# A change to a kernel

A Trainium2 kernel in Tile. Each change is traced through the code before it is run; then its result is given, and at the end why.

## The inputs

From the reference program:

~~~python
D_MODEL = 1024
BATCH = 1
SEQ = 1024
DEPTH = 2
GRID_W = 64
CTX_LEN = 256
N_EVEN = (DEPTH + 1) // 2
N_ODD = DEPTH // 2
EPS = 1e-6
ROPE_THETA = 10000.0
Q_BLOCK = 128
MOD_STD = 0.5
D_RNN = D_MODEL // 2
LRU_BLOCKS = 8
LRU_BS = D_RNN // LRU_BLOCKS
LRU_CONV_W = 4
LRU_PAD = (1, 2)
RG_C = 8.0
LRU_A_MIN = 0.9
LRU_A_MAX = 0.999
MLA_HEADS = 8
MLA_NOPE = 64
MLA_ROPE = 32
MLA_V = (D_MODEL - D_RNN) // MLA_HEADS
MLA_Q_RANK = 3 * D_MODEL // 8
MLA_KV_RANK = D_MODEL // 4
IN_AB = 2 * D_RNN + MLA_Q_RANK + MLA_KV_RANK + MLA_ROPE
DIFF_HEADS = 8
DIFF_DH = D_MODEL // (2 * DIFF_HEADS)
IN_C = 3 * D_MODEL
D_FF = 2816
FFN_CONV_W = 3
FFN_PAD = (1, 1)
kernel_name = 'hybrid_rglru_mla_diffattn_convffn_dit'
~~~

The reference program's inputs, by name, type and shape:

~~~text
x: float32 [1, 1024, 1024]
c: float32 [1, 1024]
ctx: float32 [1, 256, 1024]
c_ctx: float32 [1024]
w_mod: float32 [2, 1024, 6144]
b_mod: float32 [2, 6144]
g_norm1: float32 [2, 1024]
g_norm2: float32 [2, 1024]
w_in_ab: float32 [1, 1024, 1696]
lru_conv_w: float32 [1, 4, 512]
lru_conv_b: float32 [1, 512]
lru_gate_w: float32 [1, 2, 2, 8, 64, 64]
lru_gate_b: float32 [1, 2, 2, 512]
lru_lambda: float32 [1, 2, 512]
mla_g_q: float32 [1, 384]
mla_g_kv: float32 [1, 256]
mla_w_uq: float32 [1, 384, 768]
mla_w_ukv: float32 [1, 256, 1024]
mla_gq_nope: float32 [1, 64]
mla_gk_nope: float32 [1, 64]
mla_gq_rope: float32 [1, 32]
mla_gk_rope: float32 [1, 32]
w_out_ab: float32 [1, 1024, 1024]
w_in_c: float32 [1, 1024, 3072]
diff_gq: float32 [1, 64]
diff_gk: float32 [1, 64]
diff_lam: float32 [1, 4, 64]
diff_g_out: float32 [1, 128]
w_out_c: float32 [1, 1024, 1024]
ffn_w_up: float32 [2, 1024, 5632]
ffn_conv_w: float32 [2, 3, 2816]
ffn_conv_b: float32 [2, 2816]
ffn_w_down: float32 [2, 2816, 1024]
~~~

## The kernel

This version passes the check below. Parts that the changes do not touch are left out, as marked.

~~~python
import math
from contextlib import ExitStack
import numpy as np
import concourse.bass as bass
import concourse.bacc as bacc
import concourse.tile as tile
from concourse import mybir
from concourse.masks import make_identity
from concourse.bass_utils import run_bass_kernel_spmd
F32 = mybir.dt.float32
F32R = mybir.dt.float32r
AF = mybir.ActivationFunctionType
ALU = mybir.AluOpType
AX = mybir.AxisListType
MUL, ADD, SUB = ALU.mult, ALU.add, ALU.subtract
P = 128
D = 1024
KT = D // P
SEQ, CTX = 1024, 256
NTX, NTC = SEQ // P, CTX // P
NT = NTX + NTC
TOK = SEQ + CTX
EPS = 1e-6
DFF = 2816
NF = DFF // P
ORDER0 = """lc:2 T2a:2 na:1 f2a:2 Saa:0 T0b:2 T1b:2 Sba:0 T2b:2 mb:1 f0b:2 Sca:0 f1b:2 T0a:1 f2b:2 rc:1 eb:1 f0a:1 nc:1 ma:0 ea:0
ha:2 rb:1 V0:3 V1:3 Sab:0 o:3 la:2 Vc:3 Sc:0 T1a:1 Tc:1 hb:2 f1a:1 ra:0 mc:0 lb:2 Scb:0 Sbb:0 oc:3 hc:1 nb:1 ec:0"""
# ... lines 28 to 34 stand in the diff
for _name, _w in (
    ("c", 8), ("cc", 8), ("g1", 16), ("g2", 16), ("lcw", 16), ("lcb", 4),
    ("lgb", 16), ("lam", 8), ("gq", 3), ("gkv", 2), ("gqn", 1), ("gkn", 1),
    ("gout", 1), ("fcw", 2 * 3 * NF), ("fcb", 2 * NF),
):
    COLS[_name] = (_n, _w)
    _n += _w
NCOL = _n
class K:
    def __init__(self, tc, io):
# ... lines 45 to 60 left out
    def unit(self, src, pool=None, bufs=4, heng="p", leng="v"):
        n = src.shape[-1]
        size = 1024 if pool is None else n
        raw = self.W.tile([P, 1024], F32, tag="wr", bufs=3, name="wr")
        self.nc.sync.dma_start(raw[:, :n], src)
        pool = pool or self.W
        hi = pool.tile([P, size], F32R, tag="wh", bufs=bufs, name="wh")
        lo = pool.tile([P, size], F32R, tag="wl", bufs=bufs, name="wl")
        self.round_to(heng, hi[:, :n], raw[:, :n])
        self.rest(leng, lo[:, :n], raw[:, :n], hi[:, :n])
# ... lines 71 to 76 left out
    def rstd(self, pool, ms, n, p=P, eng="p"):
# ... lines 78 to 84 left out
            nc.vector.reciprocal(y, t)
        nc.vector.tensor_mul(t, y, y)
        nc.vector.tensor_mul(t, t, ms)
        nc.vector.tensor_scalar(t, t, -0.5, 1.5, op0=MUL, op1=ADD)
        nc.vector.tensor_mul(y, y, t)
        return y
    def col(self, name, i=0, n=1):
        o, w = COLS[name]
        assert i + n <= w
        return self.cols[:, o + i:o + i + n]
# ... lines 95 to 110 stand in the diff
            for c in range(2):
                nc.sync.dma_start(self.garow[l, which // 3, c][:, (ch % 2) * 512:(ch % 2 + 1) * 512], rows[c:c + 1, :])
        else:
            for j in range(4):
                nc.tensor.transpose(ps[:, 1, 2 * j:2 * j + 2], rows[:, j * P:(j + 1) * P], self.ident[0:2, 0:2])
            nc.vector.tensor_copy(self.mcol[l][:, 4 * ch:4 * ch + 4, :],
                                  ps[:, 1, 0:8].rearrange("p (a b) -> p a b", b=2))
    def mod_chunk_dve(self, pool, l, ch, nctx):
        nc, io = self.nc, self.io
        if pool is self.W:
            both = pool.tile([P, 1024], F32, tag="wh", bufs=4, name="macc")
            acc = [both[:, c * 512:(c + 1) * 512] for c in range(2)]
        else:
            acc = [pool.tile([P, 512], F32, tag=f"macc{c}", bufs=1, name="macc") for c in range(nctx)]
        for c in range(nctx):
            nc.gpsimd.memset(acc[c], 0.0)
            nc.sync.dma_start(acc[c][0:1, :], io["b_mod"][l:l + 1, ch * 512:(ch + 1) * 512])
        for u in range(4):
            raw = self.W.tile([P, 1024], F32, tag="wr", bufs=3, name="wr")
            nc.sync.dma_start(raw, io["w_mod"][l, ch, u])
            for kk in range(2):
                for c in range(nctx):
                    nc.vector.scalar_tensor_tensor(acc[c], raw[:, kk * 512:(kk + 1) * 512],
                                                   self.sc[:, 2 * u + kk, c:c + 1], acc[c], op0=MUL, op1=ADD)
        which = ch // 2
        ps = self.PS.tile([P, 2, 512], F32, tag="p2", bufs=4, name="modps")
        for c in range(nctx):
            if which in (2, 5):
                nc.tensor.matmul(ps[0:1, c, :], self.ones[:, 0:1], acc[c], start=True, stop=True)
                rows = self.S.tile([2, 512], F32, tag="mrow", bufs=1, name="mrow")
                nc.vector.tensor_copy(rows[0:1, :], ps[0:1, c, :])
                nc.sync.dma_start(self.garow[l, which // 3, c][:, (ch % 2) * 512:(ch % 2 + 1) * 512], rows[0:1, :])
            else:
                for j in range(4):
# ... lines 145 to 150 stand in the diff
        o = 24 * half
        self.nc.vector.scalar_tensor_tensor(a, self.mcol[l][:, o + 8:o + 16, c], 1.0,
                                            self.col("g1" if half == 0 else "g2", 8 * l, 8), op0=ADD, op1=MUL)
        self.nc.vector.tensor_copy(b, self.mcol[l][:, o:o + 8, c])
        return a, b
    def ga(self, pool, l, half, c, tag):
        t = pool.tile([P, D], F32, tag=tag, name="ga")
        self.nc.sync.dma_start(t, self.garow[l, half, c].to_broadcast([P, D]))
        return t
    def normV(self, pool, xt, AB, v, n=P, out=None):
        nc = self.nc
        A, B = AB
        xn = xt if out is None else out
        ps = self.PS.tile([P, 2, 512], F32, tag="p2", bufs=4, name="ntp")
        psv = ps.rearrange("p a (b c) -> p (a b) c", c=P)
        ss = pool.tile([P, 1], F32, tag="ss", bufs=4, name="ss")
# ... lines 167 to 177 stand in the diff
        self.split(v, uh[:, :, c0:c0 + P], ul[:, :, c0:c0 + P])
    def split(self, x, hi, lo):
        self.nc.scalar.copy(hi, x)
        self.rest("v", lo, x, hi)
    def lru_prep(self):
        nc, S = self.nc, self.S
        lam = self.col("lam", 0, 8)
        def t(nm):
            return S.tile([P, 8], F32, tag="lp_" + nm, name=nm)
# ... lines 187 to 190 left out
        nc.vector.tensor_scalar(z, e, 2.0, None, op0=ADD)
# ... lines 192 to 194 left out
        n = 21
        nc.vector.memset(s, 1.0 / n)
        for k in range(n - 2, 0, -2):
            nc.vector.tensor_mul(s, s, z2)
            nc.vector.tensor_scalar(s, s, 1.0 / k, None, op0=ADD)
        nc.vector.tensor_mul(s, s, z)
        nc.vector.tensor_scalar(ng, ng, 0.0, None, op0=ALU.max)
        nc.vector.scalar_tensor_tensor(s, s, 2.0, ng, op0=MUL, op1=ADD)
        self.sp8 = self.C.tile([P, 8], F32, tag="sp8", name="sp8")
# ... lines 204 to 211 stand in the diff
            for s, e in ((0, SEQ), (SEQ, TOK)):
                o0, o1 = (s - sh, e) if sh < 0 else (s, e - sh)
                nc.vector.scalar_tensor_tensor(xc[:, o0:o1], xr[:, o0 + sh:o1 + sh], self.col("lcw", 4 * f + tap),
                                               xc[:, o0:o1], op0=MUL, op1=ADD)
        xh = L.tile([P, TOK], F32R, tag="xh", name="xh")
        xl = L.tile([P, TOK], F32R, tag="xl", name="xl")
        self.round_to("p", xh, xc)
        self.rest("v", xl, xc, xh)
        gh, gl = self.unit(self.io["gate_w"][f], pool=L, bufs=1)
        H = []
        for d in range(2):
            gates = []
            for g in range(2):
# ... lines 225 to 237 stand in the diff
            a = L.tile([P, TOK], F32, tag="a", name="a")
            nc.scalar.activation(a, r, AF.Exp, scale=self.sp8[:, j:j + 1])
            nc.scalar.activation(r, r, AF.Tanh, scale=self.sp4[:, j:j + 1])
            nc.scalar.activation(r, r, AF.Sqrt)
            nc.gpsimd.tensor_tensor(i, i, xc, op=MUL)
            nc.vector.scalar_tensor_tensor(r, a, 1.0, r, op0=ADD, op1=MUL)
            nc.vector.tensor_mul(i, i, r)
            h = L.tile([P, TOK], F32, tag=f"h{d}", name="h")
            if d == 0:
                nc.vector.tensor_tensor_scan(h[:, SEQ:], a[:, SEQ:], i[:, SEQ:], 0.0, MUL, ADD)
                nc.vector.tensor_tensor_scan(h[:, :SEQ], a[:, :SEQ], i[:, :SEQ], h[:, TOK - 1:TOK], MUL, ADD)
            else:
                def rv(t, s, e):
                    return t[:, s:e][:, ::-1]
                nc.vector.tensor_tensor_scan(rv(h, SEQ, TOK), rv(a, SEQ, TOK), rv(i, SEQ, TOK), 0.0, MUL, ADD)
                nc.vector.tensor_tensor_scan(rv(h, 0, SEQ), rv(a, 0, SEQ), rv(i, 0, SEQ), h[:, SEQ:SEQ + 1], MUL, ADD)
            H.append(h)
        nc.vector.tensor_add(H[0], H[0], H[1])
        nc.vector.tensor_mul(H[0], H[0], gel)
        nc.sync.dma_start(self.y_d[f], H[0])
    def rope(self, pool, src, Ct, St, dst, H, half, eng):
        nc = self.nc
        w = 4 * half
        A = pool.tile([P, H, w], F32, tag="ropeA", bufs=2, name="ropeA")
        B = pool.tile([P, H, w], F32, tag="ropeB", bufs=2, name="ropeB")
        bc = [P, H, w]
        eng.tensor_tensor(A, src, Ct.unsqueeze(1).to_broadcast(bc), op=MUL)
        eng.tensor_tensor(B, src, St.unsqueeze(1).to_broadcast(bc), op=MUL)
        def halves(t, x):
            return t[:, :, x * 2 * half:(x + 1) * 2 * half].rearrange("p h (y n) -> p h y n", y=2)
        for x in range(2):
            eng.tensor_tensor(halves(dst, x), halves(A, x), halves(B, x)[:, :, ::-1, :], op=ADD)
    def evacT(self, hi, lo, ps, scale):
        nc = self.nc
        if scale is None:
            nc.scalar.copy(hi, ps)
            self.rest("v", lo, ps, hi)
        else:
            nc.scalar.activation(hi, ps, AF.Copy, scale=scale)
            nc.vector.scalar_tensor_tensor(lo, ps, scale, hi.bitcast(F32), op0=MUL, op1=SUB)
    def layer0_front(self):
        nc, io, tc = self.nc, self.io, self.tc
        with ExitStack() as st:
            with ExitStack() as st1:
                U = self.sb(st1, "u0")
                u = [[U.tile([P, KT, n], F32R, tag=f"u{x}{i}", name="u") for x in range(2)]
# ... lines 284 to 287 left out
                with ExitStack() as st2:
                    F = self.sb(st2, "front0")
                    for ch in (2, 3, 0, 1):
                        self.mod_chunk_pe(F, 0, ch)
                    AB = [self.mod_finish(0, 0, c) for c in range(2)]
# ... lines 293 to 296 left out
                    def norm(t):
                        vs[t] = F.tile([P, KT, P], F32, tag="v", bufs=2, name="v")
                        self.normV(F, xs[t], AB[t >= NTX], vs[t])
                    self.staggered(range(NT), (load, 0), (norm, 1), (lambda t: self.split(vs[t], *ut(t)), 2))
                self.lru_prep()
                L = self.sb(st, "lru", side="right")
                latents = self.latents(L, ut)
                def proj(f):
                    w = self.unit(io["w_in_fm"][f])
                    pa = self.PS.tile([P, 2, 512], F32, tag="p2", bufs=4, name="xpa")
                    pb = self.PS.tile([P, 2, 512], F32, tag="p2", bufs=4, name="xpb")
                    for i, o in enumerate((pa[:, 0, :], pa[:, 1, :], pb[:, 0, :256])):
                        for k in range(KT):
                            self.mm3(o, [x[:, k * P:(k + 1) * P] for x in w],
                                     [x[:, k, :] for x in u[i]], k == 0, k == KT - 1)
                    return pa.rearrange("p a b -> p (a b)"), pb[:, 0, :256]
# ... lines 313 to 335 stand in the diff
        parts = (("w_in_q", 384, 2, "gq", 0, 3), ("w_in_kv", 288, 3, "gkv", 3, 2))
        def product(item):
            j, t = item
            _, n, per, _, _, _ = parts[j]
            ps = pss[item] = self.PS.tile([P, 2, 512], F32, tag="p2", bufs=4, name="latp")
            for k in range(KT):
                o = (k % per) * n
                self.mm3(ps[:, 0, :n], [x[:, k, :] for x in ut(t)], [x[:, o:o + n] for x in weights[k // per]],
                         k == 0, k == KT - 1)
        def finish(item):
            j, t = item
            _, n, _, gain, k0, nk = parts[j]
            ps = pss.pop(item)
            xn = L.tile([P, 384], F32, tag="lxn", bufs=2, name="xn")
            ss = L.tile([P, 2], F32, tag="lss", bufs=4, name="ss")
            segs = [(0, nk * P)] + ([(nk * P, 32)] if j else [])
            for i, (c, w) in enumerate(segs):
                nc.scalar.activation(xn[:, c:c + w], ps[:, 0, c:c + w], AF.Square, scale=w ** -0.5,
                                     accum_out=ss[:, i:i + 1])
            m = len(segs)
            nc.vector.tensor_scalar(ss[:, :m], ss[:, :m], EPS, None, op0=ADD)
            r = self.rstd(L, ss[:, :m], m)
            for i, (c, w) in enumerate(segs):
                nc.vector.tensor_scalar(xn[:, c:c + w], ps[:, 0, c:c + w], r[:, i:i + 1], None, op0=MUL)
            if j:
                nc.sync.dma_start(self.kr_d[t], xn[:, nk * P:nk * P + 32])
            o = L.tile([P, 2, 3, P], F32R, tag="lo", bufs=2, name="o")
            for k in range(nk):
                nc.tensor.transpose(ps[:, 1, k * P:(k + 1) * P], xn[:, k * P:(k + 1) * P], self.ident)
# ... lines 365 to 376 stand in the diff
            M = self.sb(st, "mla")
            uq = [self.unit(io["w_uq"][k]) for k in range(3)]
            ukv = [self.unit(io["w_ukv"][k], pool=M, bufs=2) for k in range(2)]
            qcol = M.tile([P, 1], F32, tag="qcol", name="qcol")
            nc.vector.tensor_scalar(qcol, self.col("gqn"), 96 ** -0.5, None, op0=MUL)
            tabs = {}
            cos = M.tile([P, NTX, 32], F32, tag="cos", name="cos")
            sin = M.tile([P, NTX, 32], F32, tag="sin", name="sin")
            nc.sync.dma_start(cos, io["rope_mla"][0])
            nc.sync.dma_start(sin, io["rope_mla"][1])
            for nm in ("mla_gq_rope", "mla_gk_rope"):
# ... lines 388 to 390 left out
                Sn = M.tile([P, NTX, 32], F32, tag="S" + nm, name="St")
# ... lines 392 to 400 left out
            S = {}
            def load(t):
# ... lines 403 to 406 left out
                S[t] = (x[:, 0], x[:, 1], kr)
            def products(t):
                lh, ll, kr = S[t]
                pq = self.PS.tile([P, 2, 512], F32, tag="p2", bufs=4, name="pq")
# ... lines 411 to 414 left out
                pk = self.PS.tile([P, 2, 512], F32, tag="p2", bufs=4, name="pk")
# ... lines 416 to 428 left out
                nc.vector.tensor_scalar(ms[:, 0:8], ms[:, 0:8], 1.0 / 64, EPS, op0=MUL, op1=ADD)
                nc.vector.tensor_scalar(ms[:, 8:16], ms[:, 8:16], 1.0 / 32, EPS, op0=MUL, op1=ADD)
                nc.vector.tensor_scalar(ms[:, 16:24], ms[:, 16:24], 1.0 / 64, EPS, op0=MUL, op1=ADD)
# ... lines 432 to 451 left out
                S[t] = (qs, kst)
            def store(t):
                self.headsT(M, S[t][0], qcol, self.q_d, t)
                self.headsT(M, S[t][1], self.col("gkn"), self.k_d, t)
            self.staggered(range(NT), (load, 0), (products, 2), (store, 3))
    def headsT(self, M, x, scale, dst, t):
        nc = self.nc
        ps = self.PS.tile([P, 2, 512], F32, tag="p2", bufs=4, name="hT")
        psv = ps.rearrange("p a (b c) -> p (a b) c", c=P)
        for h in range(8):
            nc.tensor.transpose(psv[0:96, h, :], x[:, h, :], self.ident)
        o = M.tile([96, 2, 8, P], F32R, tag="hTo", bufs=2, name="hTo")
        self.evacT(o[:, 0], o[:, 1], psv[0:96], scale[0:96])
        nc.sync.dma_start(dst[:, :, :, t * P:(t + 1) * P], o.bitcast(F32))
    def mla_attn(self):
        nc, tc = self.nc, self.tc
        with ExitStack() as st:
            A = self.sb(st, "att0")
            PS = self.ps(st, "att0p")
            heads, pairs, units = {}, {}, {}
            def load(h, what):
                H = heads.setdefault(h, {})
                if what in "qk":
                    H[what] = A.tile([96, 2, TOK], F32R, tag=what, bufs=2, name=what)
                    nc.gpsimd.dma_start(H[what], (self.q_d if what == "q" else self.k_d)[:, :, h, :])
                else:
                    H[what] = A.tile([P, NT, P], F32R, tag="v", bufs=2, name="v")
                    nc.gpsimd.dma_start(H[what], self.v_d.rearrange("(t p) h c -> p t h c", p=P)[:, :, h, :])
            def ctx(op, h):
                X = pairs.setdefault(("c", h), {})
                q, k = heads[h]["q"], heads[h]["k"]
                if op == "S":
                    X["S"] = PS.tile([P, 512], F32, tag="tp", bufs=2, name="sc")
                    for i in range(2):
                        a = SEQ + i * P
                        self.mm3(X["S"][:, i * 256:(i + 1) * 256], [q[:, x, a:a + P] for x in range(2)],
                                 [k[:, x, SEQ:TOK] for x in range(2)], True, True)
                elif op == "m":
                    X["m"] = A.tile([P, 2], F32, tag="mc", bufs=2, name="m")
                    nc.vector.tensor_reduce(X["m"], X["S"].rearrange("p (a b) -> p a b", a=2), axis=AX.X, op=ALU.max,
                                            negate=True)
                elif op == "e":
                    X["p"] = A.tile([P, 512], F32, tag="pc", bufs=1, name="p")
                    X["s"] = A.tile([P, 2], F32, tag="sc", bufs=2, name="s")
                    for i in range(2):
                        c = slice(i * 256, (i + 1) * 256)
                        nc.scalar.activation(X["p"][:, c], X["S"][:, c], AF.Exp, bias=X["m"][:, i:i + 1],
                                             accum_out=X["s"][:, i:i + 1])
                elif op == "r":
                    X["r"] = A.tile([P, 2], F32, tag="rc", bufs=2, name="r")
# ... lines 502 to 506 left out
                elif op == "T":
                    X["T"] = PS.tile([P, 512], F32, tag="tp", bufs=2, name="tc")
# ... lines 509 to 512 left out
                elif op == "h":
                    X["wh"] = A.tile([P, 512], F32R, tag="whc", bufs=1, name="wh")
                    nc.scalar.copy(X["wh"], X["T"])
                elif op == "l":
                    X["wl"] = A.tile([P, 512], F32R, tag="wlc", bufs=1, name="wl")
                    self.rest("v", X["wl"], X["T"], X["wh"])
                elif op == "V":
                    X["po"] = PS.tile([P, 512], F32, tag="tp", bufs=2, name="poc")
# ... lines 521 to 527 left out
            def out(po, h, qp):
                os = A.tile([P, 256], F32, tag="os", bufs=2, name="os")
# ... lines 530 to 532 left out
            def emit(op, p):
# ... lines 534 to 538 left out
                X = pairs.setdefault(p, {})
                if op[0] == "V":
                    j = int(op[1])
                    if j == 0:
                        X["po"] = PS.tile([P, 512], F32, tag="tp", bufs=2, name="po")
                    for k in range(5 * j, 5 * j + 5):
                        v = heads[h]["v"][:, k, :]
                        nc.tensor.matmul(X["po"][:, :256], v, X["wh"][:, k, :], start=(k == 0), stop=False)
                        nc.tensor.matmul(X["po"][:, :256], v, X["wl"][:, k, :], start=False, stop=(k == NT - 1))
# ... lines 548 to 553 left out
                Y = units.setdefault((p, i), {})
                if op[0] == "S":
                    c0 = 512 * "abc".index(op[1])
                    n = min(512, TOK - c0)
                    if "S" not in Y:
                        Y["S"] = PS.tile([P, 1536], F32, tag="S", bufs=2, name="S")
                    q, k = heads[h]["q"], heads[h]["k"]
                    self.mm3(Y["S"][:, c0:c0 + n], [q[:, x, t * P:(t + 1) * P] for x in range(2)],
                             [k[:, x, c0:c0 + n] for x in range(2)], True, True)
                elif op[0] == "m":
                    Y["m"] = A.tile([P, 1], F32, tag="m", bufs=4, name="m")
                    nc.vector.tensor_reduce(Y["m"], Y["S"][:, :TOK], axis=AX.X, op=ALU.max, negate=True)
                elif op[0] == "e":
                    Y["p"] = A.tile([P, TOK], F32, tag="p", bufs=4, name="p")
                    Y["s"] = A.tile([P, 1], F32, tag="s", bufs=4, name="s")
                    nc.scalar.activation(Y["p"], Y["S"][:, :TOK], AF.Exp, bias=Y["m"], accum_out=Y["s"])
                elif op[0] == "r":
                    Y["r"] = A.tile([P, 1], F32, tag="r", bufs=4, name="r")
# ... lines 572 to 574 left out
                elif op[0] == "h":
                    if "wh" not in X:
                        X["wh"] = A.tile([P, NT, 256], F32R, tag="wh", bufs=2, name="wh")
                        X["wl"] = A.tile([P, NT, 256], F32R, tag="wl", bufs=2, name="wl")
# ... lines 579 to 583 left out
                else:
                    g = int(op[1])
                    n = min(4, NT - 4 * g)
                    if op[0] == "T":
                        Y["T", g] = PS.tile([P, 512], F32, tag="tp", bufs=2, name="tp")
# ... lines 589 to 592 left out
                    if "wf" not in X:
                        X["wf"] = A.tile([P, NT, 256], F32, tag="wf", bufs=2, name="wf")
# ... lines 595 to 600 left out
    def pipeline(self, order, npair, per, loads, load, emit):
        order = [(op, int(lag)) for op, lag in (x.split(":") for x in order.split())]
        for step in range(npair + max(lag for _, lag in order)):
            h, i = divmod(step, per)
            if i in loads and h + 1 < npair // per:
# ... lines 606 to 609 left out
    def out_proj(self, l, w_name, tiles, get_yT, ntok):
        nc, io = self.nc, self.io
        with ExitStack() as st:
            O = self.sb(st, f"out{l}")
            us = [self.unit(io[w_name][k * P:(k + 1) * P, :], pool=None if k < 4 else O) for k in range(KT)]
# ... lines 615 to 618 left out
            def mod(t):
                if l == 0 and t < 2:
                    self.mod_chunk_dve(O, 0, 10 + t, 2)
            def product(t):
                xt = O.tile([P, D], F32, tag="x", bufs=2, name="x")
                nc.sync.dma_start(xt, (self.h0 if l == 0 else self.h1)(t))
                ps = self.PS.tile([P, 2, 512], F32, tag="p2", bufs=4, name="ops")
                for b in range(2):
                    for k in range(KT):
                        self.mm3(ps[:, b, :], y[t][k], [x[:, b * 512:(b + 1) * 512] for x in us[k]], k == 0, k == KT - 1)
                h[t] = O.tile([P, D], F32, tag="tmp", bufs=3, name="tmp")
                nc.vector.tensor_mul(h[t], ps.rearrange("p a b -> p (a b)"), gas[t >= NTX])
                nc.gpsimd.tensor_tensor(h[t], h[t], xt, op=ADD)
                nc.sync.dma_start(self.hm_d[t], h[t])
            def norm(t):
                n = min(P, ntok + 2 - t * P)
                if n > 0:
# ... lines 636 to 647 stand in the diff
        raw = [O.tile([P, 4, P], F32, tag=f"yr{j}", bufs=2, name="yr") for j in range(2)]
        nc.sync.dma_start(raw[0], self.y_d.rearrange("k p t -> p k t")[:, :, c])
        part = O.tile([P, 2, 4, P], F32, tag="yp", bufs=2, name="yp")
        nc.sync.dma_start(part, self.yb_d.rearrange("j p s k t -> (j p) s k t")[:, :, :, c])
        nc.gpsimd.tensor_tensor(raw[1], part[:, 0], part[:, 1], op=ADD)
        y = []
        for j in range(2):
            h = O.tile([P, 4, P], F32R, tag=f"yh{j}", bufs=2, name="yh")
            l = O.tile([P, 4, P], F32R, tag=f"yl{j}", bufs=2, name="yl")
            self.split(raw[j], h, l)
            y += [(h[:, k, :], l[:, k, :]) for k in range(4)]
        return y
    def ffn(self, l, chunks, dst, mod_fn=None, after=None):
        nc, io = self.nc, self.io
        with ExitStack() as st:
            F = self.sb(st, f"ffn{l}")
            AB = self.AB2
            gas = None
            keep = F.tile([P, NF], F32, tag="keep", name="keep")
            mods = list(mod_fn or [])
            todo = []
            for ci, segs in enumerate(chunks):
# ... lines 670 to 672 left out
                uh = [F.tile([P, 642], F32R, tag=f"uh{k}", name="uh") for k in range(KT)]
                ul = [F.tile([P, 642], F32R, tag=f"ul{k}", name="ul") for k in range(KT)]
                for k in range(KT):
                    self.split(self.vT[:, k, :ncol], uh[k][:, :ncol], ul[k][:, :ncol])
# ... lines 677 to 690 left out
                f0 = 0
                for gi, gn in enumerate(groups):
                    hs = []
                    for f in range(f0, f0 + gn):
                        wa = self.unit(io["ffn_up"][l, f])
                        wg = self.unit(io["ffn_up"][l, NF + f])
                        pg = self.PS.tile([P, 2, 512], F32, tag="p2", bufs=4, name="pg")
                        pa = self.PS.tile([P, 2, 512], F32, tag="p2", bufs=4, name="pa")
                        pcs = {}
                        for ps, w, n in ((pg, wg, ncol), (pa, wa, ntok)):
                            pcs[id(ps)] = pieces(n)
                            for b, (c0, m) in enumerate(pieces(n)):
                                for k in range(KT):
                                    self.mm3(ps[:, b, :m], [x[:, k * P:(k + 1) * P] for x in w],
                                             (uh[k][:, c0:c0 + m], ul[k][:, c0:c0 + m]), k == 0, k == KT - 1)
# ... lines 706 to 709 left out
                        for s0, sn, left, right in segs:
# ... lines 711 to 716 left out
                            for b, (c0, m) in enumerate(pieces(ncol)):
                                lo, hi = max(c0, src), min(c0 + m, src + take)
                                if lo < hi:
                                    nc.scalar.copy(g[:, o + lo - src:o + hi - src], pg[:, b, lo - c0:hi - c0])
# ... lines 721 to 729 left out
                        nc.vector.tensor_scalar(gc[:, 1:1 + m], g[:, 1:1 + m], cw[1], self.col("fcb", l * NF + f),
                                                op0=MUL, op1=ADD)
                        nc.vector.scalar_tensor_tensor(gc[:, 1:1 + m], g[:, 0:m], cw[0], gc[:, 1:1 + m], op0=MUL, op1=ADD)
                        nc.vector.scalar_tensor_tensor(gc[:, 1:1 + m], g[:, 2:2 + m], cw[2], gc[:, 1:1 + m], op0=MUL, op1=ADD)
# ... lines 734 to 737 left out
                        for o, src, sn in where:
                            for b, (c0, m) in enumerate(pieces(ntok)):
                                lo, hi = max(c0, src), min(c0 + m, src + sn)
                                if lo < hi:
                                    nc.vector.tensor_mul(hv[:, lo:hi], gc[:, o + lo - src:o + hi - src],
                                                         pa[:, b, lo - c0:hi - c0])
# ... lines 744 to 746 left out
                    us = [self.unit(io["ffn_down"][l, f * P:(f + 1) * P, :], pool=F, bufs=2) for f in range(f0, f0 + gn)]
                    for i, t0 in enumerate(toks):
                        ps = self.PS.tile([P, 2, 512], F32, tag="p2", bufs=4, name="dps")
# ... lines 750 to 754 left out
                        nc.vector.tensor_mul(tmp, ps.rearrange("p a b -> p (a b)"), gas[t0 >= SEQ])
                        nc.gpsimd.tensor_tensor(hts[i], hts[i], tmp, op=ADD)
                        if gi == len(groups) - 1:
                            nc.sync.dma_start(dst(t0), hts[i])
                    f0 += gn
                    if mods and (gi % 2 or gi % 5 == 0):
                        mods.pop(0)(F)
# ... lines 762 to 765 left out
    def layer1_front(self):
        nc, io = self.nc, self.io
        with ExitStack() as st:
            U = self.sb(st, "u1")
            u = [[U.tile([P, KT, P], F32R, tag=f"u{x}{t}", name="u") for x in range(2)] for t in range(NT)]
            AB = [self.mod_finish(1, 0, c) for c in range(2)]
            with ExitStack() as st2:
                M = self.sb(st2, "proj1")
                vs = {}
                def load(t):
                    if t < 5:
                        vs[t] = M.tile([P, KT, P], F32, tag="x", bufs=2, name="x")
# ... lines 778 to 781 left out
                def norm(t):
                    if t >= 5:
                        v = M.tile([P, KT, P], F32, tag="v", bufs=1, name="v")
                        self.normV(M, vs[t], AB[t >= NTX], v)
                        vs[t] = v
                    self.split(vs[t], *u[t])
# ... lines 788 to 802 left out
                def weigh(blk):
                    weights[blk] = [self.unit(io["w_in_c"][blk, w], pool=M if blk % 2 else None) for w in range(4)]
                def project(item):
                    blk, t = item
                    if t == 5 and blk != order[-1]:
                        weigh(order[order.index(blk) + 1])
                    us = weights[blk]
                    ps = pss[item] = self.PS.tile([P, 2, 512], F32, tag="p2", bufs=4, name="pj")
                    for k in range(KT):
                        o = (k % 2) * 512
                        self.mm3(ps[:, 0, :], [x[:, k, :] for x in u[t]],
                                 [x[:, o:o + 512] for x in us[k // 2]], k == 0, k == KT - 1)
                def finish(item):
                    blk, t = item
                    ps = pss.pop(item)
# ... lines 818 to 832 left out
                    nc.vector.tensor_scalar(ms, ms, 1.0 / 64, EPS, op0=MUL, op1=ADD)
# ... lines 834 to 851 left out
                weigh(4)
                items = [(blk, t) for blk in order for t in range(NT if blk >= 2 else NTX)]
                first = (lambda f: lambda item: f(item[1]) if item[0] == 4 else None)
                self.staggered(items, (first(load), 0), (first(norm), 1), (project, 2), (finish, 3))
    def lam_prep(self):
        nc, S = self.nc, self.S
        raw = self.W.tile([P, 1024], F32, tag="wr", bufs=3, name="lv")
        nc.sync.dma_start(raw[:, 0:256], self.io["diff_lam"].to_broadcast([P, 256]))
        lv = raw[:, 0:256].rearrange("p (a b) -> p a b", b=64)
        pr = raw[:, 256:384].rearrange("p (a b) -> p a b", b=64)
        nc.vector.tensor_mul(pr, lv[:, 0:4:2, :], lv[:, 1:4:2, :])
        s = S.tile([P, 2], F32, tag="lsm", name="lsm")
# ... lines 864 to 867 left out
        nc.vector.tensor_scalar(self.nlam, self.nlam, -LAM_INIT, None, op0=ADD)
        self.gout = self.C.tile([P, 1], F32, tag="gouts", name="gouts")
        nc.vector.tensor_scalar(self.gout, self.col("gout"), 1.0 - LAM_INIT, None, op0=MUL)
    def diff_attn(self):
        nc, tc = self.nc, self.tc
        with ExitStack() as st:
            A = self.sb(st, "att1")
            PS = self.ps(st, "att1p")
            s0 = A.tile([P, 8, NTX], F32, tag="s0", name="s0")
            heads, units = {}, {}
            def load(h, what):
                H = heads.setdefault(h, {})
                if what == "k":
                    H["k"] = A.tile([P, 2, 2, TOK], F32R, tag="k", bufs=2, name="k")
                    for a in range(2):
                        nc.gpsimd.dma_start(H["k"][64 * a:64 * a + 64], self.dk_d[:, h])
                elif what == "q":
                    H["q"] = A.tile([P, 2, SEQ], F32R, tag="q", bufs=2, name="q")
                    nc.gpsimd.dma_start(H["q"], self.dq_d.rearrange("x d h m t -> (x d) h m t")[:, h])
                else:
                    H["v"] = A.tile([P, NT, P], F32, tag="v", bufs=2, name="v")
                    nc.sync.dma_start(H["v"], self.dv_d.rearrange("(t p) c -> p t c", p=P)[:, :, h * P:(h + 1) * P])
            def emit(op, p):
# ... lines 891 to 893 left out
                Y = units.setdefault((p, i), {})
                if op[0] == "S":
                    m, j = int(op[1]), "abc".index(op[2])
                    c0, n = 512 * j, min(512, TOK - 512 * j)
                    if ("S", m) not in Y:
                        Y["S", m] = PS.tile([P, 1536], F32, tag="S", bufs=2, name="S")
                    for x in range(2):
                        nc.tensor.matmul(Y["S", m][:, c0:c0 + n], heads[h]["q"][:, m, t * P:(t + 1) * P],
                                         heads[h]["k"][:, x, m, c0:c0 + n], start=(x == 0), stop=(x == 1))
                elif op[0] == "m":
                    m = int(op[1])
                    Y["m", m] = A.tile([P, 1], F32, tag=f"m{m}", bufs=4, name="m")
                    nc.vector.tensor_reduce(Y["m", m], Y["S", m][:, :TOK], axis=AX.X, op=ALU.max, negate=True)
                elif op[0] == "e":
                    m = int(op[1])
                    Y["p", m] = A.tile([P, TOK], F32, tag=f"p{m}", bufs=4 - m, name="p")
                    if m:
                        Y["s"] = A.tile([P, 1], F32, tag="s", bufs=4, name="s")
                    nc.scalar.activation(Y["p", m], Y["S", m][:, :TOK], AF.Exp, bias=Y["m", m],
                                         accum_out=Y["s"] if m else s0[:, h, t:t + 1])
                elif op[0] == "s":
                    Y["r"] = A.tile([P, 1], F32, tag="r", bufs=4, name="r")
                    nc.vector.reciprocal(Y["r"], Y["s"])
                    Y["tt"] = A.tile([P, 1], F32, tag="tt", bufs=4, name="tt")
                    nc.vector.scalar_tensor_tensor(Y["tt"], s0[:, h, t:t + 1], self.nlam, Y["r"], op0=MUL, op1=MUL)
                elif op[:2] == "pa":
                    nc.gpsimd.tensor_scalar(Y["p", 1], Y["p", 1], Y["tt"], 1.0, op0=MUL, op1=MUL)
                elif op[:2] == "pb":
                    nc.gpsimd.tensor_tensor(Y["p", 0], Y["p", 0], Y["p", 1], op=ADD)
                elif op[0] == "T":
                    g = int(op[1])
                    Y["T", g] = PS.tile([P, 512], F32, tag="tp", bufs=2, name="tp")
                    for k in range(min(4, NT - 4 * g)):
                        nc.tensor.transpose(Y["T", g][:, k * P:(k + 1) * P],
                                            Y["p", 0][:, (4 * g + k) * P:(4 * g + k + 1) * P], self.ident)
                elif op[0] == "h":
                    g = int(op[1])
                    n = min(4, NT - 4 * g)
                    if "w" not in Y:
                        Y["w"] = A.tile([P, TOK], F32, tag="w", bufs=4, name="w")
                    c = slice(4 * g * P, (4 * g + n) * P)
                    nc.scalar.copy(Y["w"][:, c], Y["T", g][:, :n * P])
                elif op[0] == "V":
                    j = int(op[1])
                    if j == 0:
                        Y["po"] = PS.tile([P, 512], F32, tag="tp", bufs=2, name="po")
                    for k in range(5 * j, 5 * j + 5):
                        nc.tensor.matmul(Y["po"][:, :P], Y["w"][:, k * P:(k + 1) * P], heads[h]["v"][:, k, :],
                                         start=(k == 0), stop=(k == NT - 1))
                else:
                    os = A.tile([P, P], F32, tag="os", bufs=2, name="os")
# ... lines 945 to 952 left out
    def yT1(self, O, t):
# ... lines 954 to 960 left out
        nc.vector.scalar_tensor_tensor(ms, ms, 1.0 / P, self.es0[:, t, :], op0=MUL, op1=ADD)
        r = self.rstd(O, ms, 8, eng="a")
        nc.vector.tensor_mul(o, o, r.unsqueeze(2).to_broadcast([P, 8, P]))
        ps = self.PS.tile([P, 2, 512], F32, tag="p2", bufs=4, name="otp")
        psv = ps.rearrange("p a (b c) -> p (a b) c", c=P)
        for k in range(KT):
            nc.tensor.transpose(psv[:, k, :], o[:, k, :], self.ident)
        h = O.tile([P, KT, P], F32R, tag="yh", bufs=2, name="yh")
        l = O.tile([P, KT, P], F32R, tag="yl", bufs=2, name="yl")
        self.evacT(h, l, psv, self.gout)
        return [(h[:, k, :], l[:, k, :]) for k in range(KT)]
    def build(self, stop=99):
        nc, tc, io = self.nc, self.tc, self.io
        with ExitStack() as st:
            self.C = self.sb(st, "const")
            self.S = self.sb(st, "small")
            self.W = self.sb(st, "weights")
            DR = self.sb(st, "scratch", space=bass.MemoryType.DRAM)
            for nm, shape in (("q_d", (96, 2, 8, TOK)), ("k_d", (96, 2, 8, TOK)),
                              ("v_d", (TOK, 8, P)), ("yb_d", (2, 64, 2, 4, TOK)),
                              ("y_d", (4, P, TOK)),
                              ("dq_d", (2, 64, 8, 2, SEQ)), ("dk_d", (64, 8, 2, 2, TOK)), ("dv_d", (TOK, 1024)), ("do_d", (SEQ, 1024))):
                setattr(self, nm, DR.tile(list(shape), F32, tag=nm, name=nm))
            self.latT_d = [DR.tile([P, 2, 5, P], F32, tag=f"lt{t}", name="lt") for t in range(NT)]
            self.kr_d = [DR.tile([P, 32], F32, tag=f"kr{t}", name="kr") for t in range(NT)]
            self.hm_d = [DR.tile([P, D], F32, tag=f"hm{t}", name="hm") for t in range(NT)]
            self.h1_d = [DR.tile([P, D], F32, tag=f"h1{t}", name="h1") for t in range(NT)]
            self.v1_d = [DR.tile([P, KT, P], F32, tag=f"v1{t}", name="v1") for t in range(5)]
# ... lines 989 to 1001 left out
            self.sc = C.tile([P, KT, 2], F32, name="sc")
            for c, nm in enumerate(("c", "cc")):
                v = self.col(nm, 0, 8)
                nc.scalar.activation(self.sc[:, :, c], v, AF.Sigmoid)
# ... lines 1006 to 1009 left out
            with ExitStack() as s2:
                self.PS = self.ps(s2, "psA")
# ... lines 1012 to 1015 left out
            with ExitStack() as s2:
                self.PS = self.ps(s2, "psB")
                self.vT = self.sb(s2, "vT0").tile([P, KT, 642], F32, name="vT")
                self.AB2 = [self.mod_finish(0, 1, c) for c in range(2)]
                self.out_proj(0, "w_out_ab", range(NT), self.yT0, 640)
                mods = [(lambda F, ch=ch: self.mod_chunk_dve(F, 1, ch, 2 if ch < 4 else 1)) for ch in range(12)]
                def after(F, ci):
                    if ci == 0:
                        return [lambda i=i: self.norm_next(F, self.hm_d[5 + i], self.AB2[i >= 3], i) for i in range(5)]
                    AB = self.mod_finish(1, 0, 0)
# ... lines 1026 to 1048 left out
def layout(i):
# ... lines 1050 to 1087 left out
    rows = SEQ // 64
# ... lines 1089 to 1109 left out
~~~

## The check

Each version is built for the chip and then run in the instruction-level simulator with its race detector on. The run must end, and the outputs must be finite and agree with the reference within bounds. A version can fail by a data race, a semaphore race, a deadlock, NaN or inf, wrong values, a read of memory that it has not written, or a refusal by the build. The simulator fills memory that was never written with NaN and refuses most reads of bytes that still belong to an earlier tile. Tile gives a tile its slot at its first write; tiles of one tag take their slots in the order in which the code first writes them, while other ready work may be reordered; a deadlock over slots is found when the kernel is built.

## Change 1, to the kernel above

~~~diff
--- before.py
+++ after.py
@@ -28,7 +28,7 @@
 ORDER1 = """e0b:1 oa:2 S1aa:0 S1ca:0 S1ba:0 T1b:2 T2b:2 h1b:2 m1a:0 S0aa:0 smb:1 S0ca:0 S0ba:0 pab:1 T0a:1 pbb:1 m0a:0 h2b:2 e1a:0
 V0b:2 h0a:1 S1ab:0 e0a:0 sma:0 S1cb:0 paa:0 S1bb:0 V1b:2 pba:0 ob:2 T1a:1 h1a:1 S0ab:0 T2a:1 S0cb:0 m1b:0 h2a:1 e1b:0 S0bb:0
 T0b:1 V0a:1 h0b:1 m0b:0 V1a:1"""
-MODS = ((4, 5), (6, 7), (8, 9), ())
+MODS = dict(f0="", f1="", f2="", f3="", e="p4 p5 p6 p7 p8 p9")
 LAM_INIT = 0.8 - 0.6 * math.exp(-0.3)
 COLS = {}
 _n = 0
@@ -95,16 +95,17 @@
     def mod_chunk_pe(self, pool, l, ch):
         nc, io = self.nc, self.io
         ps = self.PS.tile([P, 2, 512], F32, tag="p2", bufs=4, name="modps")
-        brow = pool.tile([1, 512], F32, tag="brow", bufs=2, name="brow")
+        raws = dict(tag="wr", bufs=3, name="wr") if pool is self.W else dict(tag="mr", bufs=6, name="mr")
+        brow = pool.tile([P, 1024], F32, **raws)[0:1, :512]
         nc.sync.dma_start(brow, io["b_mod"][l:l + 1, ch * 512:(ch + 1) * 512])
         for u in range(4):
-            raw = pool.tile([P, 1024], F32, tag="mr", bufs=6, name="mr")
+            raw = pool.tile([P, 1024], F32, **raws)
             nc.sync.dma_start(raw, io["w_mod"][l, ch, u])
             for kk in range(2):
                 nc.tensor.matmul(ps[0:2, 0, :], self.sc[:, 2 * u + kk, :], raw[:, kk * 512:(kk + 1) * 512],
                                  start=(u == 0 and kk == 0), stop=False)
         nc.tensor.matmul(ps[0:2, 0, :], self.ones[0:1, 0:2], brow, start=False, stop=True)
-        rows = pool.tile([2, 512], F32, tag="mrow", bufs=2, name="mrow")
+        rows = self.S.tile([2, 512], F32, tag="mrow", bufs=1, name="mrow")
         nc.vector.tensor_copy(rows, ps[0:2, 0, :])
         which = ch // 2
         if which in (2, 5):
@@ -145,6 +146,12 @@
                     nc.tensor.matmul(ps[:, c, j:j + 1], acc[c][:, j * P:(j + 1) * P], self.ones[:, 0:1],
                                      start=True, stop=True)
                 nc.vector.tensor_copy(self.mcol[l][:, 4 * ch:4 * ch + 4, c], ps[:, c, 0:4])
+    def mods0(self, place):
+        for x in MODS[place].split():
+            if x[0] == "p":
+                self.mod_chunk_pe(self.W, 0, int(x[1:]))
+            else:
+                self.mod_chunk_dve(self.W, 0, int(x[1:]), 2)
     def mod_finish(self, l, half, c):
         a = self.C.tile([P, 8], F32, tag=f"A{l}{half}{c}", name="A")
         b = self.C.tile([P, 8], F32, tag=f"B{l}{half}{c}", name="B")
@@ -167,11 +174,14 @@
         nc.scalar.activation(ps.rearrange("p a b -> p (a b)")[:n], xt[:n], AF.Square, accum_out=ss[:n])
         nc.vector.tensor_scalar(ss[:n], ss[:n], 1.0 / D, EPS, op0=MUL, op1=ADD)
         r = self.rstd(pool, ss[:n], 1, p=n)
-        nc.vector.tensor_scalar(xn[:n], xt[:n], r, None, op0=MUL)
+        nc.gpsimd.tensor_scalar(xn[:n], xt[:n], r, 1.0, op0=MUL, op1=MUL)
         for k in range(KT):
             nc.tensor.transpose(psv[:, k, :n], xn[:n, k * P:(k + 1) * P], self.ident[:n, :n])
         for k in range(KT):
-            nc.vector.tensor_scalar(v[:, k, :n], psv[:, k, :n], A[:, k:k + 1], B[:, k:k + 1], op0=MUL, op1=ADD)
+            if k < 5:
+                nc.vector.tensor_scalar(v[:, k, :n], psv[:, k, :n], A[:, k:k + 1], B[:, k:k + 1], op0=MUL, op1=ADD)
+            else:
+                nc.scalar.activation(v[:, k, :n], psv[:, k, :n], AF.Identity, scale=A[:, k:k + 1], bias=B[:, k:k + 1])
     def normT(self, pool, xt, AB, uh, ul, c0):
         v = pool.tile([P, KT, P], F32, tag="v", bufs=2, name="v")
         self.normV(pool, xt, AB, v)
@@ -204,8 +214,9 @@
         self.sp4 = self.C.tile([P, 8], F32, tag="sp4", name="sp4")
         nc.vector.tensor_scalar(self.sp8, s, -8.0, None, op0=MUL)
         nc.vector.tensor_scalar(self.sp4, s, 4.0, None, op0=MUL)
-    def lru(self, L, f, xr, gel):
+    def lru(self, L, f, xg):
         nc = self.nc
+        xr, gel = xg[f]
         xc = L.tile([P, TOK], F32, tag="xc", name="xc")
         nc.vector.tensor_scalar(xc, xr, self.col("lcw", 4 * f + 1), self.col("lcb", f), op0=MUL, op1=ADD)
         for tap, sh in ((0, -1), (2, 1), (3, 2)):
@@ -225,13 +236,15 @@
                 out = L.tile([P, TOK], F32, tag=f"gate{g}", bufs=2 if g == 0 else 1, name="gate")
                 gs = slice((2 * d + g) * P, (2 * d + g + 1) * P)
                 w = (gh[:, gs], gl[:, gs])
+                yield
                 pa = self.PS.tile([P, 2, 512], F32, tag="p2", bufs=4, name="gpa")
-                pb = self.PS.tile([P, 2, 512], F32, tag="p2", bufs=4, name="gpb")
-                for o, c0, n in ((pa[:, 0, :], 0, 512), (pa[:, 1, :], 512, 512), (pb[:, 0, :256], 1024, 256)):
+                if g == 0:
+                    pb = self.PS.tile([P, 2, 512], F32, tag="p2", bufs=4, name="gpb")
+                for o, c0, n in ((pa[:, 0, :], 0, 512), (pa[:, 1, :], 512, 512), (pb[:, g, :256], 1024, 256)):
                     self.mm3(o, w, (xh[:, c0:c0 + n], xl[:, c0:c0 + n]), True, True)
                 b = self.col("lgb", (2 * d + g) * 4 + f)
                 nc.scalar.activation(out[:, 0:SEQ], pa.rearrange("p a b -> p (a b)"), AF.Sigmoid, bias=b)
-                nc.scalar.activation(out[:, SEQ:TOK], pb[:, 0, :256], AF.Sigmoid, bias=b)
+                nc.scalar.activation(out[:, SEQ:TOK], pb[:, g, :256], AF.Sigmoid, bias=b)
                 gates.append(out)
             r, i = gates
             j = 4 * d + f
@@ -313,23 +326,22 @@
                 xg = {}
                 def inputs(f):
                     pa, pb = proj(f)
+                    gel = L.tile([P, TOK], F32, tag="gel", bufs=2, name="gel")
                     xr = L.tile([P, TOK], F32, tag="xr", bufs=1, name="xr")
                     nc.scalar.copy(xr[:, :SEQ], pa)
                     nc.scalar.copy(xr[:, SEQ:], pb)
+                    xg[f] = (xr, gel)
+                    yield
                     pa, pb = proj(4 + f)
-                    gel = L.tile([P, TOK], F32, tag="gel", bufs=2, name="gel")
                     nc.scalar.activation(gel[:, :SEQ], pa, AF.Gelu_apprx_tanh)
                     nc.scalar.activation(gel[:, SEQ:], pb, AF.Gelu_apprx_tanh)
-                    xg[f] = (xr, gel)
-                mods = MODS
                 for f in range(4):
-                    inputs(f)
-                    self.lru(L, f, *xg[f])
-                    if f < 2:
-                        latents(f)
-                    for ch in mods[f]:
-                        self.mod_chunk_dve(self.W, 0, ch, 2)
+                    ins, rec = inputs(f), self.lru(L, f, xg)
+                    for who in (ins, 0, rec, ins, 0, rec, 0, rec, 0, rec, 0, rec):
+                        next(who or latents, None)
+                    self.mods0(f"f{f}")
             self.mla_up()
+            self.mods0("e")
     def latents(self, L, ut):
         nc, io = self.nc, self.io
         weights, pss = {}, {}
@@ -365,12 +377,12 @@
             for k in range(nk):
                 self.evacT(o[:, 0, k, :], o[:, 1, k, :], ps[:, 1, k * P:(k + 1) * P], self.col(gain, k))
             nc.sync.dma_start(self.latT_d[t][:, :, k0:k0 + nk, :], o[:, :, :nk, :].bitcast(F32))
-        def run(j):
+        def weigh(item):
+            j, t = item
             wname, n, per, _, _, _ = parts[j]
-            for w in range((KT + per - 1) // per):
+            for w in range((KT + per - 1) // per if t == 0 else 0):
                 weights[w] = self.unit(io[wname][w][:, :min(per, KT - w * per) * n])
-            self.staggered([(j, t) for t in range(NT)], (product, 0), (finish, 1))
-        return run
+        return self.staggering([(j, t) for j in range(2) for t in range(NT)], (weigh, 0), (product, 0), (finish, 1))
     def mla_up(self):
         nc, io = self.nc, self.io
         with ExitStack() as st:
@@ -636,12 +648,16 @@
                     xn = O.tile([P, D], F32, tag="xn", bufs=2, name="xn")
                     self.normV(O, h[t], self.AB2[0], self.vT[:, :, t * P:t * P + n], n, xn)
             self.staggered(tiles, (load, 0), (product, 1), (norm, 2), (mod, 4))
-    def staggered(self, items, *stages):
+    def staggering(self, items, *stages):
         items = list(items)
         for s in range(len(items) + max(lag for _, lag in stages)):
             for fn, lag in stages:
                 if 0 <= s - lag < len(items):
                     fn(items[s - lag])
+            yield
+    def staggered(self, items, *stages):
+        for _ in self.staggering(items, *stages):
+            pass
     def yT0(self, O, t):
         nc = self.nc
         c = slice(t * P, (t + 1) * P)
~~~

### Trace

1. The hunks in order.
   - `MODS` becomes a dict. Only place "e" holds work: `p4` to `p9`.
   - `mod_chunk_pe`: `brow` moves into tag "wr" (bufs=3, pool W) or "mr" (bufs=6). `rows` moves to S, tag "mrow", bufs=1.
   - `mods0` is new and dispatches chunks.
   - `normV`: the row scaling moves to GpSimd, and the affine for k=5..7 moves to ScalarE, reading PSUM.
   - `lru` becomes a generator with four yields. `pb` is shared by the two gates, in banks 0 and 1.
   - `inputs` becomes a generator with one yield. The f loop interleaves `ins`, `rec` and `latents`.
   - `latents` returns one `staggering` generator over 20 items, with `weigh` loading weights at t == 0.
   - `staggering` yields after each step, and `staggered` drains it.

2. `mod_chunk_pe` with W. `brow` lives until the closing matmul, and four raws follow in a tag of three slots. Could raw 2 be stuck behind `brow`? Slots: brow, raw0, raw1, and raw2 needs a free one. raw0 is released once its two matmuls have run, and slots come from a free pool, so raw2 takes raw0's slot and raw3 takes raw1's. `brow` keeps its own slot until `start=False, stop=True`. In pool F, one brow and four raws fit in six slots. The bytes read, `[0:1, :512]`, are exactly those the DMA writes. The K=1 matmul has both operands starting at partition 0.

3. `mods0("e")` comes after `mla_up`, still under psA. Chunks 4 and 5 give `which` 2 and write garow half 0. Chunks 6 to 9 write mcol. The printed readers, `mod_finish(0, 1, c)` and `out_proj`, come in the psB part. Chunks 10 and 11 are still made in `out_proj`. The write-before-read order holds.

4. `normV`. `nc.gpsimd.tensor_scalar(xn[:n], xt[:n], r, 1.0, ...)` touches SBUF tiles only, so GpSimd's ban on PSUM is not met. It works partition by partition. The affine: k=4 (VectorE) and k=5 (ScalarE) lie in the same bank 1. The Trainium skill's PSUM page says that two engines reading one bank and quadrant together collide. Both reads belong to one PSUM tile, and Tile serializes same-bank pairs of two engines within a tensor, so they are ordered. `AF.Identity` with [P,1] scale and bias computes the same A*x+B.

5. `lru` and `pb`. At g=0 the write goes to `pb[:, 0, :256]`, at g=1 to `pb[:, 1, :256]`: 1 KiB in each of two banks, each matmul group with its own start flag. `xr, gel = xg[f]` runs at the first `next(rec)`, after `xg[f]` is set at the first `next(ins)`. `gel` is written at the second `next(ins)` and read in the last rec part. The generator trips: rec appears 5 times for 4 yields plus the tail, and ins 2 times for 1 yield plus the tail. Both finish.

6. Trips of `latents`. The tuple `(ins, 0, rec, ins, 0, rec, 0, rec, 0, rec, 0, rec)` has five zeros, so four f give 20 calls. The generator has `len(items) + max lag` = 20 + 1 = 21 steps. Call 1 runs s=0 and call 20 runs s=19, whose finish is item 18. Step s=20, `finish((1, 9))`, is never called, and no printed line after the loop drains the generator. So `kr_d[9]` and `latT_d[9][:, :, 3:5]` are never written. `mla_up` runs its stages over `range(NT)`, t=9 included. The body of its load is left out, but it supplies `x` and `kr` for every t. This is a fault of never-written memory, provided the build gets that far.

7. Weight slots under the new interleaving. `unit` uses W with tags "wh" and "wl", bufs=4. For j=0, `per` = 2, so `weigh` makes (8 + 1) // 2 = 4 units, with no pool argument: all four slots of each tag. They are made at call 1, s=0. Product (0, t) reads all four through `weights[k // per]` for every t, and t=9 is s=9, the tenth call, which is the last zero of f=1. So none of the four is released before product (0, 9).

8. What asks for a slot in between? In f=0: ins makes `proj(0)`, whose one unit is released after its matmuls. The zero makes the four units. rec makes `gate_w` in pool L. Then the second ins runs `proj(4 + f)`, whose first line is `w = self.unit(io["w_in_fm"][f])`, in W. That is a fifth live wh/wl tile. It has to wait for one of the four latent units.

9. Can the products up to (0, 9) be reordered ahead of `proj(4)` and free a slot? Product (0, 0) is already traced. Product (0, 1) creates a PS tile of tag "p2", and `proj(4)` creates `pa` and `pb` of the same tag before it in the code. Tiles of one tag are first written in code order, so product (0, 1)'s tile cannot be first written before `pa`. The first write of `pa` is a matmul reading the fifth unit.
   The cycle: fifth wh waits for the release of a latent unit; that waits for product (0, 9); its p2 tile waits for `pa`'s first write; that waits for the fifth wh. No reordering breaks it.
   The replaced code ran each latent pass whole after `self.lru`, with no W unit requested between the weights and their last product.

10. Is the cycle peculiar to j=0? For j=1, `per` = 3 gives (8 + 2) // 3 = 3 units, leaving one slot for `proj`, which works. The cycle is already met at f=0 with j=0.

11. PSUM slots apart from that: `pb` held over one yield, the latent tiles of s-1 and s, and one `pa` fit in four p2 slots, as finish (s-1) frees its tile before the next `pa`. No second cycle arises there.

12. Weighing. Two faults stand. The slot cycle of steps 7 to 9 holds on every schedule and is met while the kernel is built. The missing final step of `latents` would show as a read of unwritten DRAM, but only in a version that got through scheduling. The forecast is a deadlock over the wh/wl slots, found at build time.

Verdict before the run: it deadlocks (chance of passing: 2 in 100).

### Result

The version deadlocked.

~~~text
DeadlockException: Deadlock detected!
Tile wh_806 (needed by I-808, InstTensorScalarPtr from kernel.py::53) is waiting for a slot of tag 'wh' (without tag= or offset=, a tile's tag is its name) of pool 'weights' (bufs=4); all of that tag's slots are held by wh_738, wh_744, wh_750, wh_756.
Tile wr_1305 (needed by I-1306, InstDMACopy from kernel.py::65) is waiting for a slot of tag 'wr' (without tag= or offset=, a tile's tag is its name) of pool 'weights' (bufs=3); all of that tag's slots are held by wr_1154, wr_1298, wr_804.
Tile wh_1300 (needed by I-1302, InstTensorScalarPtr from kernel.py::53) is waiting for a slot of tag 'wh' (without tag= or offset=, a tile's tag is its name) of pool 'lru' (bufs=1); all of that tag's slots are held by wh_799.
If the tiles on a line above must be live at the same time, raise bufs= for their tag or give some of them another tag.
  line 1122, in kernel: with tile.TileContext(nc, schedule_with_timeline_sim=True) as tc:
~~~

## Trying a fix

Step 9 found it: wh_806 is the fifth unit, of `proj(4)`; wh_738, wh_744, wh_750 and wh_756 are the j=0 latent units. All ten j=0 products must run between two `proj` calls. The new counts also mend step 6's missing call.

~~~diff
--- before.py
+++ after.py
@@ -338,5 +338,6 @@
                 for f in range(4):
                     ins, rec = inputs(f), self.lru(L, f, xg)
-                    for who in (ins, 0, rec, ins, 0, rec, 0, rec, 0, rec, 0, rec):
+                    gap = (0,) * (1 if f else 3)
+                    for who in (ins, rec, ins) + (gap + (rec,)) * 4:
                         next(who or latents, None)
                     self.mods0(f"f{f}")
~~~

At f=0 both `ins` calls precede twelve latent calls, so product (0, 9) is issued before `proj(1)`. The three j=1 units leave one W slot for each later `proj`. The counts 12 + 4 + 4 + 4 = 24 cover the 21 steps. At most three p2 tiles are live at once, and no tile is added. The remaining risk is a fault elsewhere in the change that the build never reached. Chance of passing: 85 in 100.

The patched version passed the check.

The pass confirms that the patch cures the fault with all pools unchanged; it was not run on a chip. "must run between two `proj` calls" is too strong: a further unit in another pool could also serve. That wh_806 belongs to `proj(4)` is read from the code. The patch gives up the latent step between the two `ins` calls, also for f=1 to 3, where the j=1 units leave a slot free.

## Why change 1 failed

The rule that decides the case comes from the check's description: a tile gets its slot at its first write, and tiles of one tag are first written in code order. When the code asks for another tile of a tag while a pass holds every slot of it, the pass must be able to run, up to the release of the first of those slots, without waiting for that tile. Other ready work may be reordered ahead of the request, but here the "p2" tile of product (0, 1) comes after the `pa` of `proj(4)` in its tag, so the pass could not go on. Before the change, each latent pass ran whole after `self.lru`, which kept `proj` out of it.

The second fault has its own rule: a staggered pass needs one resumption for each item plus the largest lag. `staggered` supplied them all by draining its loop; the bare `next` calls did not.

On a chip. The build stops while the instructions are being ordered, so no program exists and nothing reaches a chip.

The trace in hindsight. Steps 7 to 9 decided it, and the four holders in the message bear out the full tag. The "p2" link in step 9 fits but is not named by the message. The recount agrees: five zeros in the tuple, 20 calls, 21 steps, four units for j=0 and three for j=1.

The second fault, in step 6, stands in the code but never showed in a run. The patched version lacks it: after 12 + 4 + 4 calls, the first latent call of f=3 runs `finish((1, 9))`. Step 6 relied partly on the left-out body of `mla_up`'s `load`. Step 10's claim for j=1 fits the passing run, in which `proj` asks for W units while the three j=1 units are live, but it was not tested alone.

To carry over. When a pass that keeps all slots of a tag live is cut into generator steps, list every request for that tag between its first and last step and check whether anything, such as the order within another shared tag, makes the rest of the pass wait on that request. Count the resumptions against the items plus the largest lag.
